# A change to a kernel

A Trainium2 kernel in Tile. Each change is traced through the code before it is run; then its result is given, and at the end why.

## The inputs

From the reference program:

~~~python
D_MODEL = 1024
BATCH = 1
SEQ = 2048
DEPTH = 1
HEAD_DIM = 64
D_MIX = D_MODEL
RG_WIDTH = 3 * D_MIX // 8
HG_WIDTH = 3 * D_MIX // 8
SC_WIDTH = D_MIX - RG_WIDTH - HG_WIDTH
RG_HEADS = RG_WIDTH // HEAD_DIM
HG_HEADS = HG_WIDTH // HEAD_DIM
RG_CONV = 4
SC_CONV = 3
FFN_CONV = 3
RG_C = 8.0
HG_CHUNK = 64
D_FF = 2816
PLE_DIM = 256
EPS = 1e-6
PROJ_SIZES = [RG_WIDTH, RG_WIDTH,
              HG_WIDTH, HG_WIDTH, HG_WIDTH, HG_WIDTH,
              SC_WIDTH, SC_WIDTH, SC_WIDTH]
N_PROJ = sum(PROJ_SIZES)
PROJ_SPLITS = [int(s) for s in np.cumsum(PROJ_SIZES)[:-1]]
kernel_name = 'hymba_style_rglru_hgrn2_shortconv_hybrid'
_drawn_inputs = setup_inputs
def setup_inputs(seed: int = 0) -> dict:
    key = jax.random.key(seed)
    ks = jax.random.split(key, 24)
    n = jax.random.normal
    f32 = jnp.float32
    u = jax.random.uniform(ks[10], (DEPTH, RG_WIDTH), f32, 0.9, 0.999)
    a0 = u ** (1.0 / RG_C)
    rg_lambda = jnp.log(a0) - jnp.log1p(-a0)
    return {
        'x': n(ks[0], (BATCH, SEQ, D_MODEL), f32),
        'p': n(ks[1], (DEPTH, BATCH, SEQ, PLE_DIM), f32),
        'norm_mix_gain': 1.0 + 0.02 * n(ks[2], (DEPTH, D_MODEL), f32),
        'w_in': n(ks[3], (DEPTH, D_MODEL, N_PROJ), f32) * D_MODEL ** -0.5,
        'rg_conv_w': n(ks[4], (DEPTH, RG_CONV, RG_WIDTH), f32) * RG_CONV ** -0.5,
        'rg_conv_b': 0.01 * n(ks[5], (DEPTH, RG_WIDTH), f32),
        'rg_w_r': n(ks[6], (DEPTH, RG_HEADS, HEAD_DIM, HEAD_DIM), f32) * HEAD_DIM ** -0.5,
        'rg_b_r': 0.01 * n(ks[7], (DEPTH, RG_HEADS, HEAD_DIM), f32),
        'rg_w_i': n(ks[8], (DEPTH, RG_HEADS, HEAD_DIM, HEAD_DIM), f32) * HEAD_DIM ** -0.5,
        'rg_b_i': 0.01 * n(ks[9], (DEPTH, RG_HEADS, HEAD_DIM), f32),
        'rg_lambda': rg_lambda,
        'hg_lower_bounds': 0.1 * n(ks[11], (DEPTH, HG_WIDTH), f32),
        'sc_conv_w': n(ks[12], (DEPTH, SC_CONV, SC_WIDTH), f32) * SC_CONV ** -0.5,
        'mix_out_gain': 1.0 + 0.02 * n(ks[13], (DEPTH, D_MIX), f32),
        'w_out': n(ks[14], (DEPTH, D_MIX, D_MODEL), f32) * D_MIX ** -0.5,
        'norm_ffn_gain': 1.0 + 0.02 * n(ks[15], (DEPTH, D_MODEL), f32),
        'ffn_w_up': n(ks[16], (DEPTH, D_MODEL, 2 * D_FF), f32) * D_MODEL ** -0.5,
        'ffn_conv_w': n(ks[17], (DEPTH, FFN_CONV, 2 * D_FF), f32) * FFN_CONV ** -0.5,
        'ffn_w_down': n(ks[18], (DEPTH, D_FF, D_MODEL), f32) * D_FF ** -0.5,
        'ple_w_proj': n(ks[19], (DEPTH, PLE_DIM, D_MODEL), f32) * PLE_DIM ** -0.5,
        'ple_w_gate': n(ks[20], (DEPTH, D_MODEL, D_MODEL), f32) * D_MODEL ** -0.5,
        'final_norm_gain': 1.0 + 0.02 * n(ks[21], (D_MODEL,), f32),
    }
def setup_inputs(seed=0):
    import zlib
    import numpy as np
    out = dict(_drawn_inputs(seed))
    spreads = {}
    factors = {'rg_b_r': 23.712,
     'rg_b_i': 8.0,
     'mix_out_gain': 4.031,
     'norm_ffn_gain': 5.063,
     'final_norm_gain': 7.536}
    for name, (base, spread) in spreads.items():
        noise = np.random.default_rng([zlib.crc32(name.encode()), seed]).standard_normal(out[name].shape)
        drawn = base * np.exp(spread * noise) if base else spread * noise
        out[name] = __import__('jax').numpy.asarray(drawn.astype(out[name].dtype))
    for name, factor in factors.items():
        out[name] = (out[name] * factor).astype(out[name].dtype)
    return out
~~~

## The kernel

This version passes the check below.

~~~python
from contextlib import ExitStack
import numpy as np
import concourse.bass as bass
import concourse.tile as tile
from concourse import mybir
from concourse._compat import with_exitstack
F32 = mybir.dt.float32
F32R = mybir.dt.float32r
I32 = mybir.dt.int32
AF = mybir.ActivationFunctionType
ALU = mybir.AluOpType
AX = mybir.AxisListType
P = 128
SEQ = 2048
NH = 2
TH = SEQ // NH
CH = 512
NC = TH // CH
D = 1024
KD = D // P
DFF = 2816
NJ = DFF // P
PLE = 256
NP = PLE // P
EPS = 1e-6
C = 64
NL = 6
JG = 4
VCOLS = [("g1", 8), ("g2", 8), ("g3", 8), ("gm", 8), ("rcw", 12), ("rcb", 3), ("rbr", 3), ("rbi", 3),
         ("lam", 3), ("hlb", 3), ("scw", 6), ("fcw", 132)]
VOFF = {}
NV = 0
for _n, _w in VCOLS:
    VOFF[_n] = NV
    NV += _w
KIDENT, KONES, KBLK = 0, 128, 256
NK = 384
@with_exitstack
def trunk(ctx, tc, xT, pT, w_in, w_out, w_up, w_down, w_pp, w_pg, wr_bd, wi_bd, vecs, consts, masks, out):
    nc = tc.nc
    cp = ctx.enter_context(tc.tile_pool(name="cp", bufs=1))
    wp = ctx.enter_context(tc.tile_pool(name="wp", bufs=3))
    bp = ctx.enter_context(tc.tile_pool(name="bp", bufs=34))
    sp = ctx.enter_context(tc.tile_pool(name="sp", bufs=4))
    mm = ctx.enter_context(tc.tile_pool(name="mm", bufs=2, space=bass.MemoryType.PSUM))
    sm = ctx.enter_context(tc.tile_pool(name="sm", bufs=4, space=bass.MemoryType.PSUM))
    ACT = nc.scalar.activation
    TT = nc.vector.tensor_tensor
    TS = nc.vector.tensor_scalar
    STT = nc.vector.scalar_tensor_tensor
    MUL, ADD, SUB = ALU.mult, ALU.add, ALU.subtract
    MM = nc.tensor.matmul
    uid = [0]
    def nm(s):
        uid[0] += 1
        return f"{s}_{uid[0]}"
    def t4(name="t4", dt=F32):
        return bp.tile([P, TH], dt, tag="b", name=nm(name))
    def split_chunk(src, name):
        t = t4(name, F32R)
        split(t[:, :CH], t[:, CH:], src)
        return t
    def t2(name="t2"):
        return sp.tile([P, CH], F32, tag="t2", name=nm(name))
    def ps2(name="ps2"):
        return mm.tile([P, TH], F32, tag="mm", name=nm(name))
    def ps1(n=CH, name="ps1"):
        return sm.tile([P, n], F32, tag="sm", name=nm(name))
    def cks(c):
        return slice(c * CH, (c + 1) * CH)
    wlist = []
    def ffn_order():
        ev = []
        groups = [list(range(j0, min(j0 + JG, NJ))) for j0 in range(0, NJ, JG)]
        for gi, js in enumerate(groups):
            for i, j in enumerate(js):
                ev.append(("up", j, None))
                if gi > 0 and i == (0 if gi < len(groups) - 1 else len(js) - 1):
                    ev.append(("down", gi - 1, groups[gi - 1]))
        ev.append(("down", len(groups) - 1, groups[-1]))
        return ev
    def kc(w):
        return w.rearrange("p k c -> p (k c)")
    IN_UNITS = [9, 6, 12, 15, 10, 7, 13, 16, 11, 8, 14, 17, 0, 3, 1, 4, 2, 5, 20, 22, 18, 21, 23, 19]
    for _ in range(NH):
        wlist += [kc(w_in[m]) for m in IN_UNITS]
        wlist += [kc(w_out[m]) for _ in range(NC) for m in range(KD)]
        for ev, i, js in ffn_order():
            if ev == "up":
                wlist += [kc(w_up[i]), kc(w_up[NJ + i])]
            else:
                per = KD // len(js)
                for m0 in range(0, KD, per):
                    wlist.append(w_down[m0 : m0 + per, :, js[0] : js[-1] + 1, :].rearrange("m p j c -> p m (j c)"))
        wlist += [kc(w_pg[m]) for _ in range(NC) for m in range(KD)]
    wq = []
    wpos = [0]
    def w_issue():
        if wpos[0] >= len(wlist):
            return
        src = wlist[wpos[0]]
        wpos[0] += 1
        w = wp.tile([P, 2, D], F32R, tag="w", name=nm("w"))
        raw = wp.tile([P, D], F32, tag="wr", name=nm("wr"), bufs=2)
        dst = raw
        if len(src.shape) == 3:
            dst = dst.rearrange("p (a b) -> p a b", b=src.shape[2])
        nc.sync.dma_start(dst, src)
        split(w[:, 0, :], w[:, 1, :], raw)
        wq.append(w)
    def w_next(ahead=2):
        while len(wq) <= ahead and wpos[0] < len(wlist):
            w_issue()
        return wq.pop(0)
    def split(hi, lo, src):
        ACT(hi, src, AF.Copy)
        TT(lo, src, hi.bitcast(F32), op=SUB)
    def wsl(w, k):
        return w[:, 0, k * P : (k + 1) * P], w[:, 1, k * P : (k + 1) * P]
    def mm3(ps, wk, rk, start, stop):
        MM(ps, wk[0], rk[0], start=start, stop=False)
        MM(ps, wk[0], rk[1], start=False, stop=False)
        MM(ps, wk[1], rk[0], start=False, stop=stop)
    def hsl(t):
        return t[:, :CH], t[:, CH:]
    def proj_gen(ps, w, hs, order=None, k0=0, k1=KD):
        order = order or list(range(KD))
        for i in range(k0, k1):
            k = order[i]
            mm3(ps, wsl(w, k), hsl(hs[k]), i == 0, i == len(order) - 1)
            yield
    def run(g):
        for _ in g:
            pass
    kt = cp.tile([P, NK], F32, name="kt")
    nc.scalar.dma_start(kt, consts)
    ident = kt[:, KIDENT : KIDENT + P]
    onecol = kt[:, KONES : KONES + 1]
    blk = kt[:, KBLK : KBLK + P]
    vt = cp.tile([P, NV], F32, name="vt")
    nc.scalar.dma_start(vt, vecs)
    def vec(name, i):
        o = VOFF[name] + i
        return vt[:, o : o + 1]
    epsc = cp.tile([P, 1], F32, name="epsc")
    nc.vector.memset(epsc, EPS)
    class Norm:
        def __init__(self):
            self.acc = None
        def add(self, src):
            sq = t2("sq")
            ACT(sq, src, AF.Square)
            if self.acc is None:
                self.acc = sq
            else:
                TT(self.acc, self.acc, sq, op=ADD)
        def rstd(self):
            pm = ps1(4, "pm")
            for t in range(4):
                MM(pm[:, t : t + 1], self.acc[:, t * P : (t + 1) * P], onecol, start=True, stop=True)
            v = sp.tile([P, 16], F32, tag="tiny", name=nm("v"), bufs=4)
            m, r, s, u = (v[:, 4 * i : 4 * i + 4] for i in range(4))
            TS(m, pm, 1.0 / D, EPS, op0=MUL, op1=ADD)
            ACT(s, m, AF.Sqrt)
            nc.vector.reciprocal(r, s)
            TT(u, r, r, op=MUL)
            TT(u, u, m, op=MUL)
            TS(u, u, -0.5, 1.5, op0=MUL, op1=ADD)
            TT(r, r, u, op=MUL)
            self.r = r
        def bcast(self):
            pr = ps1(name="pr")
            for t in range(4):
                MM(pr[:, t * P : (t + 1) * P], self.r[:, t : t + 1].to_broadcast([P, P]), ident, start=True, stop=True)
            return pr
    def head_norm(y, gain, scale=1.0):
        sq = t4("sqh")
        ACT(sq, y, AF.Square, scale=scale)
        yield
        for c in range(NC):
            pm = ps1(name="pmh")
            MM(pm, blk, sq[:, cks(c)], start=True, stop=True)
            ACT(sq[:, cks(c)], pm, AF.Ln, bias=epsc)
        ACT(sq, sq, AF.Exp, scale=-0.5)
        STT(y, y, gain, sq, op0=MUL, op1=MUL)
    ms = cp.tile([P, 64], F32, name="ms")
    nc.vector.memset(ms, 0.0)
    lam = vt[:, VOFF["lam"] : VOFF["lam"] + 3]
    c_neg, c_y, c_s, c_s2, c_p, nc8, pc8 = (ms[:, 3 * i : 3 * i + 3] for i in range(7))
    lbw, lbs, hlb, hom = (ms[:, 24 + 3 * i : 27 + 3 * i] for i in range(4))
    g8 = ms[:, 40:43]
    def derived():
        TS(c_neg, lam, -1.0, None, op0=MUL)
        TT(c_y, lam, c_neg, op=ALU.min)
        ACT(c_y, c_y, AF.Exp)
        hl = vt[:, VOFF["hlb"] : VOFF["hlb"] + 3]
        TT(lbw, hl, hl, op=SUB)
        ACT(lbw, lbw, AF.Exp)
        nc.vector.reciprocal(lbs, lbw)
        TT(lbw, lbw, lbs, op=MUL)
        TT(hlb, lbw, lbw, op=SUB)
        TS(hom, hlb, -1.0, 1.0, op0=MUL, op1=ADD)
        TS(c_s, c_y, 2.0, None, op0=ADD)
        nc.vector.reciprocal(c_s2, c_s)
        TT(c_s, c_y, c_s2, op=MUL)
        TT(c_s2, c_s, c_s, op=MUL)
        nc.vector.memset(c_p, 1.0 / 17)
        for i in (15, 13, 11, 9, 7, 5, 3, 1):
            TT(c_p, c_p, c_s2, op=MUL)
            TS(c_p, c_p, 1.0 / i, None, op0=ADD)
        TT(c_p, c_p, c_s, op=MUL)
        TS(c_neg, c_neg, 0.0, None, op0=ALU.max)
        STT(c_p, c_p, 2.0, c_neg, op0=MUL, op1=ADD)
        TS(pc8, c_p, 8.0, None, op0=MUL)
        TS(nc8, c_p, -8.0, None, op0=MUL)
        TS(g8, vt[:, VOFF["gm"] + 3 : VOFF["gm"] + 6], 0.125, None, op0=MUL)
    rgw = cp.tile([P, 2, 3, P], F32, name="rgw")
    mk = cp.tile([P, NL, C], I32, name="mk")
    utail = cp.tile([P, 3, 3], F32, name="utail")
    ctail = cp.tile([P, 2, 2], F32, name="ctail")
    ftail = cp.tile([P, 2 * NJ, 2], F32, name="ftail")
    hcar = cp.tile([P, 3], F32, name="hcar")
    scar = cp.tile([P, 3, C], F32, name="scar")
    def conv(dst, src, taps, bias, tail, first, last):
        n = len(taps)
        if bias is None:
            ACT(dst, src, AF.Copy, scale=taps[0])
        else:
            ACT(dst, src, AF.Identity, scale=taps[0], bias=bias)
        for d in range(1, n):
            STT(dst[:, d:TH], src[:, 0 : TH - d], taps[d], dst[:, d:TH], op0=MUL, op1=ADD)
            if not first:
                STT(dst[:, 0:d], tail[:, n - 1 - d : n - 1], taps[d], dst[:, 0:d], op0=MUL, op1=ADD)
        if not last:
            nc.vector.tensor_copy(tail, src[:, TH - n + 1 : TH])
    def h_apply(hf, c, pr, xs=None):
        ts = []
        for k in range(KD):
            s = t2("hx")
            if xs is None:
                nc.gpsimd.dma_start(s, xT[k, :, hf * TH + c * CH : hf * TH + (c + 1) * CH])
            STT(s, xs[k][:, cks(c)] if xs else s, vec("g1", k), pr, op0=MUL, op1=MUL)
            ts.append(split_chunk(s, "h"))
        return ts
    def stats_stream(hf, c):
        n = Norm()
        for k in range(KD):
            s = t2("xs")
            nc.gpsimd.dma_start(s, xT[k, :, hf * TH + c * CH : hf * TH + (c + 1) * CH])
            ACT(s, s, AF.Square)
            if n.acc is None:
                n.acc = s
            else:
                TT(n.acc, n.acc, s, op=ADD)
        n.rstd()
        return n
    h = [None] * NC
    xs = [t4("x0") for _ in range(KD)]
    for c in range(NC):
        for k in range(KD):
            (nc.scalar if k % 2 else nc.gpsimd).dma_start(xs[k][:, cks(c)], xT[k, :, cks(c)])
    for c in range(NC):
        n = Norm()
        for k in range(KD):
            n.add(xs[k][:, cks(c)])
        n.rstd()
        h[c] = h_apply(0, c, n.bcast(), xs)
    derived()
    nc.scalar.dma_start(mk, masks)
    nc.scalar.dma_start(rgw[:, 0], wr_bd)
    nc.scalar.dma_start(rgw[:, 1], wi_bd)
    nc.vector.memset(hcar, 0.0)
    nc.vector.memset(scar, 0.0)
    for hf in range(NH):
        first, last = hf == 0, hf == NH - 1
        T0 = hf * TH
        mx = tc.alloc_tile_pool(name=f"mx{hf}", bufs=1)
        accs, qzs = [], []
        for i in range(NC):
            t = mx.tile([P, 8, P], F32, name=nm("acc"))
            nc.gpsimd.memset(t, 0.0)
            accs.append(t)
        for i in range(2):
            t = mx.tile([P, 8, 2, C], F32, name=nm("qz"))
            nc.gpsimd.memset(t, 0.0)
            qzs.append(t)
        y = [None] * KD
        z = {}
        def hg_f(j, ps):
            f, K = t4("f"), t4("K")
            ACT(f, ps, AF.Sigmoid)
            TS(f, f, hom[:, j : j + 1], hlb[:, j : j + 1], op0=MUL, op1=ADD)
            TS(K, f, -1.0, 1.0, op0=MUL, op1=ADD)
            T = t4("T")
            tl = [f]
            o = 0
            for l in range(NL):
                n = TH >> (l + 1)
                src = tl[-1].rearrange("p (n two) -> p n two", two=2)
                dst = T[:, o : o + n]
                TT(dst, src[:, :, 0], src[:, :, 1], op=MUL)
                tl.append(dst)
                o += n
            z["K", j], z["T", j] = K, tl
        def hg_q(j, ps):
            Q, dv = t4("Q"), t4("dv")
            ACT(Q, ps, AF.Silu)
            TT(dv, Q, z["K", j], op=MUL)
            TT(Q, Q, z["T", j][0], op=MUL)
            z["Q", j], z["dv", j] = Q, dv
        def hg_v(j, ps):
            v = t4("v")
            ACT(v, ps, AF.Copy)
            z["v", j] = v
        def hg_g(j, ps):
            sg = t4("sg")
            ACT(sg, ps, AF.Silu)
            z["sg", j] = sg
        def rg_u(j, ps):
            u = t4("u")
            conv(u, ps, [vec("rcw", j * 4 + 3 - d) for d in range(4)], vec("rcb", j), utail[:, j, :], first, last)
            z["u", j] = u
        def rg_g(j, ps):
            g = t4("ge")
            ACT(g, ps, AF.Gelu_apprx_tanh)
            z["ge", j] = g
        def sc_c(j, ps):
            cc = t4("cc")
            ACT(cc, ps, AF.Copy)
            z["cc", j] = cc
        def sc_v(j, ps):
            cc, yt = z["cc", j], t4("ysc")
            TT(cc, cc, ps, op=MUL)
            conv(yt, cc, [vec("scw", j * 3 + 2 - d) for d in range(3)], None, ctail[:, j, :], first, last)
            z["y", j] = yt
        def sc_b(j, ps):
            TT(z["y", j], z["y", j], ps, op=MUL)
        EVAC = [(9, hg_f), (6, hg_q), (12, hg_v), (15, hg_g), (0, rg_u), (3, rg_g), (20, sc_c), (22, sc_v), (18, sc_b)]
        def evac(m, ps):
            for b0, fn in EVAC:
                if b0 <= m < b0 + (3 if b0 < 18 else 2):
                    fn(m - b0, ps)
        done = [0]
        def gemm():
            ws, pss = [w_next(), w_next()], [ps2("pz"), ps2("pz")]
            for c in range(NC):
                for i in range(2):
                    yield from proj_gen(pss[i][:, cks(c)], ws[i], h[c])
                    if c == NC - 1:
                        evac(IN_UNITS[i], pss[i])
                        done[0] += 1
            for m in IN_UNITS[2:]:
                w, ps = w_next(), ps2("pz")
                for c in range(NC):
                    yield from proj_gen(ps[:, cks(c)], w, h[c])
                evac(m, ps)
                done[0] += 1
        G = gemm()
        def fill(n):
            for _ in range(n):
                if next(G, 1) == 1:
                    return
        def fill_to(units):
            while done[0] < units and next(G, 1) is None:
                pass
        def weave(chain, units, steps):
            quanta = (units - done[0]) * NC * KD
            i = 0
            for _ in chain:
                i += 1
                fill(max(0, round(quanta * i / steps) - round(quanta * (i - 1) / steps)))
            fill_to(units)
        def hg_chain(j):
            K, Q, dv, v, tl = (z[n, j] for n in ("K", "Q", "dv", "v", "T"))
            for c in range(NC):
                pd = ps1(name="pd")
                MM(pd, blk, dv[:, cks(c)], start=True, stop=True)
                STT(dv[:, cks(c)], v[:, cks(c)], 64.0, pd, op0=MUL, op1=MUL)
            for l in range(NL):
                hb = 1 << l
                n = TH // (2 * hb)
                qz = qzs[l % 2]
                Kv = K.rearrange("p (n two h) -> p n two h", two=2, h=hb)
                Qv = Q.rearrange("p (n two h) -> p n two h", two=2, h=hb)
                Tv = tl[l].rearrange("p (n two) -> p n two", two=2)
                for hd in range(2):
                    rows = slice(hd * C, (hd + 1) * C)
                    ACT(qz[rows, :, hd, :].rearrange("p a (n h) -> p a n h", h=hb),
                        Q[rows, :].rearrange("p (a n two h) -> p a n two h", a=8, two=2, h=hb)[:, :, :, 1, :], AF.Copy)
                TT(Qv[:, :, 1, :], Qv[:, :, 1, :], Tv[:, :, 0:1].to_broadcast([P, n, hb]), op=MUL)
                yield
                pls = []
                for c in range(NC):
                    pl = ps1(name="pl")
                    for t in range(4):
                        tk = c * CH + t * P
                        MM(pl[:, t * P : (t + 1) * P], K[:, tk : tk + P], qz[:, c * 4 + t].rearrange("p a b -> p (a b)"),
                           start=True, stop=True)
                    pls.append(pl)
                TT(Kv[:, :, 0, :], Kv[:, :, 0, :], Tv[:, :, 1:2].to_broadcast([P, n, hb]), op=MUL)
                for c in range(NC):
                    av = accs[c].rearrange("p a (n two h) -> p a n two h", two=2, h=hb)[:, :, :, 1, :]
                    mv = mk[:, l, :].rearrange("p (n h) -> p n h", h=hb)[:, None, :, :].to_broadcast([P, 8, C // hb, hb])
                    nc.vector.copy_predicated(av, mv, pls[c].rearrange("p (a n h) -> p a n h", a=8, h=hb))
            yield
            prevS = scar[:, j, :]
            for c in range(NC):
                vT, kT = t2("vT"), t2("kT")
                for src, dst in ((v, vT), (K, kT)):
                    pt = ps1(name="pt")
                    for t in range(4):
                        tk = c * CH + t * P
                        nc.tensor.transpose(pt[:, t * P : (t + 1) * P], src[:, tk : tk + P], ident)
                    ACT(dst, pt, AF.Copy)
                yield
                pu = [ps1(4 * C, "pu"), ps1(4 * C, "pu")]
                for n in range(8):
                    t, rows = n // 2, slice((n % 2) * C, (n % 2) * C + C)
                    for hd in range(2):
                        cols = slice(t * P + hd * C, t * P + (hd + 1) * C)
                        MM(pu[n % 2][hd * C : (hd + 1) * C, t * C : (t + 1) * C], kT[rows, cols], vT[rows, cols],
                           start=True, stop=True)
                S = mx.tile([P, 8, C], F32, tag="S", name=nm("S"), bufs=2)
                Sin = []
                for n in range(8):
                    Sin.append(prevS)
                    STT(S[:, n, :], prevS, tl[NL][:, c * 8 + n : c * 8 + n + 1],
                        pu[n % 2][:, (n // 2) * C : (n // 2 + 1) * C], op0=MUL, op1=ADD)
                    prevS = S[:, n, :]
                pi = ps1(name="pi")
                for t in range(4):
                    for hd in range(2):
                        MM(pi[hd * C : (hd + 1) * C, t * P : (t + 1) * P], vT[:, t * P + hd * C : t * P + (hd + 1) * C],
                           accs[c][:, t * 2 + hd, :], start=True, stop=True)
                TT(dv[:, cks(c)], dv[:, cks(c)], pi, op=ADD)
                yield
                po = ps1(name="po")
                for n in range(8):
                    for hd in range(2):
                        rows = slice(hd * C, (hd + 1) * C)
                        MM(po[rows, n * C : (n + 1) * C], Sin[n][rows, :],
                           Q[rows, c * CH + n * C : c * CH + (n + 1) * C], start=True, stop=True)
                TT(dv[:, cks(c)], dv[:, cks(c)], po, op=ADD)
            if not last:
                nc.vector.tensor_copy(scar[:, j, :], prevS)
            yield from head_norm(dv, g8[:, j : j + 1], 0.125)
            TT(dv, dv, z["sg", j], op=MUL)
            y[3 + j] = dv
        def rg_chain(j):
            u = z["u", j]
            gates = [t4("r"), t4("ig")]
            for c in range(NC):
                for gi, bname in ((0, "rbr"), (1, "rbi")):
                    pg = ps1(name="pg")
                    MM(pg, rgw[:, gi, j, :], u[:, cks(c)], start=True, stop=True)
                    ACT(gates[gi][:, cks(c)], pg, AF.Sigmoid, bias=vec(bname, j))
            r, ig = gates
            a = t4("a")
            ACT(a, r, AF.Exp, scale=nc8[:, j : j + 1])
            ACT(r, r, AF.Tanh, scale=pc8[:, j : j + 1])
            TT(u, u, ig, op=MUL)
            yield
            ACT(ig, a, AF.Square)
            STT(r, ig, 1.0, r, op0=ADD, op1=MUL)
            ACT(r, r, AF.Sqrt)
            TT(u, u, r, op=MUL)
            nc.vector.tensor_tensor_scan(u, a, u, 0.0 if first else hcar[:, j : j + 1], op0=MUL, op1=ADD)
            if not last:
                nc.vector.tensor_copy(hcar[:, j : j + 1], u[:, TH - 1 : TH])
            TT(u, u, z["ge", j], op=MUL)
            yield
            yield from head_norm(u, vec("gm", j))
            y[j] = u
        def sc_chain(j):
            yield
            yield from head_norm(z["y", j], vec("gm", 6 + j))
            y[6 + j] = z["y", j]
        fill_to(4)
        weave(hg_chain(0), 8, 12)
        weave(hg_chain(1), 12, 12)
        weave(hg_chain(2), 16, 12)
        weave(rg_chain(0), 18, 3)
        weave(rg_chain(1), 20, 3)
        weave(rg_chain(2), 22, 3)
        weave(sc_chain(0), 24, 2)
        mx.release()
        order = [3, 4, 5, 0, 1, 2, 6, 7]
        ys = [[None] * KD for _ in range(NC)]
        def ysplit(k):
            for c in range(NC):
                ys[c][k] = split_chunk(y[k][:, cks(c)], "ys")
        for k in order[:-1]:
            ysplit(k)
        x = [None] * KD
        h = [[None] * KD for _ in range(NC)]
        def out_evac(c, m, ps, n):
            xr = t2("xr")
            nc.gpsimd.dma_start(xr, xT[m, :, T0 + c * CH : T0 + (c + 1) * CH])
            if c == 0:
                x[m] = t4("x")
            TT(x[m][:, cks(c)], xr, ps, op=ADD)
            n.add(x[m][:, cks(c)])
        def h2_apply(c, pr):
            for k in range(KD):
                s = t2("h2x")
                STT(s, x[k][:, cks(c)], vec("g2", k), pr, op0=MUL, op1=MUL)
                h[c][k] = split_chunk(s, "h2")
                yield
        norms = [Norm(), Norm()]
        happ = iter(())
        for c in range(NC):
            for m0 in range(0, KD, 2):
                ps = ps2("po2")
                pr2 = [ps[:, cks(0)], ps[:, cks(1)]]
                if c == 0 and m0 == 0:
                    chain = sc_chain(1)
                    next(chain)
                    ws = [w_next(), w_next()]
                    g = [proj_gen(pr2[i], ws[i], [ys[c][k] or y[3] for k in range(KD)], order, 0, KD - 1) for i in range(2)]
                    next(chain)
                    run(g[0])
                    run(chain)
                    ysplit(7)
                    run(g[1])
                    for i in range(2):
                        run(proj_gen(pr2[i], ws[i], ys[c], order, KD - 1, KD))
                        out_evac(c, m0 + i, pr2[i], norms[c])
                else:
                    for i in range(2):
                        g = proj_gen(pr2[i], w_next(), ys[c], order)
                        for q, _ in enumerate(g):
                            if q % 4 == 1:
                                next(happ, None)
                        out_evac(c, m0 + i, pr2[i], norms[c])
                        if c == 1 and m0 == 0:
                            if i == 0:
                                norms[0].rstd()
                            else:
                                happ = h2_apply(0, norms[0].bcast())
        run(happ)
        ff = tc.alloc_tile_pool(name=f"ff{hf}", bufs=5)
        acts = {}
        def up(j, head=False):
            ms_ = (j, NJ + j)
            ws, pss = [None] * 2, [None] * 2
            gu = [None] * 2
            def cv(i):
                m = ms_[i]
                t = t4("gu") if i == 0 else ff.tile([P, TH], F32, tag="ff", name=nm("u"))
                conv(t, pss[i], [vec("fcw", m * 3 + 2 - d) for d in range(3)], None, ftail[:, m, :], first, last)
                gu[i] = t
            if head:
                for i in range(2):
                    ws[i], pss[i] = w_next(), ps2("pu2")
                run(proj_gen(pss[0][:, cks(0)], ws[0], h[0]))
                norms[1].rstd()
                run(proj_gen(pss[1][:, cks(0)], ws[1], h[0], None, 0, 4))
                run(h2_apply(1, norms[1].bcast()))
                run(proj_gen(pss[1][:, cks(0)], ws[1], h[0], None, 4, 8))
                for i in range(2):
                    run(proj_gen(pss[i][:, cks(1)], ws[i], h[1]))
                    cv(i)
            else:
                for i in range(2):
                    ws[i], pss[i] = w_next(), ps2("pu2")
                    for c in range(NC):
                        run(proj_gen(pss[i][:, cks(c)], ws[i], h[c]))
                    cv(i)
            g, u = gu
            ACT(g, g, AF.Silu)
            TT(g, g, u, op=MUL)
            hi, lo = t4("ahi", F32R), t4("alo", F32R)
            split(hi, lo, g)
            acts[j] = (hi, lo)
        xs = [[None] * KD for _ in range(NC)]
        def xsplit(c, k):
            xs[c][k] = split_chunk(x[k][:, cks(c)], "xs")
        def down_one(js, w, mi, m, c):
            n = len(js)
            ps = ps1(name="pdn")
            for i, j in enumerate(js):
                mm3(ps, wsl(w, mi * n + i), [a[:, cks(c)] for a in acts[j]], i == 0, i == n - 1)
            TT(x[m][:, cks(c)], x[m][:, cks(c)], ps, op=ADD)
        def down(js, end):
            per = KD // len(js)
            if not end:
                for m0 in range(0, KD, per):
                    w = w_next()
                    for mi in range(per):
                        for c in range(NC):
                            down_one(js, w, mi, m0 + mi, c)
            else:
                ws = [w_next() for _ in range(KD // per)]
                for c in range(NC):
                    for m in range(KD):
                        down_one(js, ws[m // per], m % per, m, c)
                        xsplit(c, m)
        evs = ffn_order()
        for i, (ev, k, js) in enumerate(evs):
            if ev == "up":
                up(k, i == 0)
            else:
                down(js, i == len(evs) - 1)
            if i == len(evs) // 2 and not last:
                nstats = [stats_stream(hf + 1, c) for c in range(NC)]
        ff.release()
        pws = []
        for i in range(2):
            raw, hi, lo = t4("pwr"), t4("pwh", F32R), t4("pwl", F32R)
            nc.sync.dma_start(raw.rearrange("p (m a) -> p m a", m=4), w_pp[4 * i : 4 * i + 4].rearrange("m p k c -> p m (k c)"))
            split(hi, lo, raw)
            pws.append((hi, lo))
        pps = []
        for c in range(NC):
            raw, hi, lo = t4("pr"), t4("ph", F32R), t4("pl", F32R)
            nc.gpsimd.dma_start(raw.rearrange("p (k t) -> p k t", k=NP), pT[:, :, T0 + c * CH : T0 + (c + 1) * CH].rearrange("k p t -> p k t"))
            split(hi, lo, raw)
            pps.append((hi, lo))
        def finish(c, n):
            pr = n.bcast()
            for m in range(KD):
                s = t2("o")
                STT(s, x[m][:, cks(c)], vec("g3", m), pr, op0=MUL, op1=MUL)
                nc.gpsimd.dma_start(out[m, :, T0 + c * CH : T0 + (c + 1) * CH], s)
        fnorm = [Norm(), Norm()]
        hn = [None] * NC
        for c in range(NC):
            for m in range(KD):
                pp = ps1(name="pp")
                for k in range(NP):
                    wk = [a[:, ((m % 4) * NP + k) * P : ((m % 4) * NP + k + 1) * P] for a in pws[m // 4]]
                    mm3(pp, wk, [a[:, cks(k)] for a in pps[c]], k == 0, k == NP - 1)
                ps = ps2("pgt")[:, :CH]
                run(proj_gen(ps, w_next(), xs[c]))
                g = t2("g")
                ACT(g, ps, AF.Sigmoid)
                TT(g, g, pp, op=MUL)
                TT(x[m][:, cks(c)], x[m][:, cks(c)], g, op=ADD)
                fnorm[c].add(x[m][:, cks(c)])
                if c == 1 and m == 0:
                    fnorm[0].rstd()
                if c == 1 and m == 1:
                    finish(0, fnorm[0])
                if c == 1 and m == 2 and not last:
                    hn[0] = h_apply(hf + 1, 0, nstats[0].bcast())
        if not last:
            hn[1] = h_apply(hf + 1, 1, nstats[1].bcast())
        fnorm[1].rstd()
        finish(1, fnorm[1])
        h = hn
def _tiles(w, nk):
    k, m = w.shape
    return np.ascontiguousarray(w.reshape(nk, P, m // P, P).transpose(2, 1, 0, 3))
def _cols(v):
    return v.reshape(-1, P).T
def _consts():
    k = np.zeros((P, NK), np.float32)
    k[:, KIDENT : KIDENT + P] = np.eye(P)
    k[:, KONES : KONES + P] = 1.0
    for i in range(2):
        k[i * 64 : i * 64 + 64, KBLK + i * 64 : KBLK + i * 64 + 64] = 1.0 / 64
    s = np.arange(P)[:, None]
    mk = np.zeros((P, NL, C), np.int32)
    for l in range(NL):
        hb = 1 << l
        i = np.arange(C)[None, :]
        t = (i // hb) * 2 * hb + hb + i % hb
        mk[:, l, :] = (s // (2 * hb) == t // (2 * hb)) & (s % (2 * hb) < hb)
    return k, mk
def kernel(**inputs):
    import concourse.bacc as _bacc
    from concourse.bass_utils import run_bass_kernel_spmd as _run
    a = {k: np.asarray(v) for k, v in inputs.items()}
    def blockdiag(w):
        o = np.zeros((P, 3, P), np.float32)
        for i in range(6):
            r = (i % 2) * 64
            o[r : r + 64, i // 2, r : r + 64] = w[0, i]
        return o
    def taps(w):
        n, c = w.shape
        return w.reshape(n, c // P, P).transpose(2, 1, 0).reshape(P, -1)
    parts = {
        "g1": _cols(a["norm_mix_gain"][0]), "g2": _cols(a["norm_ffn_gain"][0]), "g3": _cols(a["final_norm_gain"]),
        "gm": _cols(a["mix_out_gain"][0]), "rcw": taps(a["rg_conv_w"][0]), "rcb": _cols(a["rg_conv_b"][0]),
        "rbr": _cols(a["rg_b_r"][0].reshape(-1)), "rbi": _cols(a["rg_b_i"][0].reshape(-1)),
        "lam": _cols(a["rg_lambda"][0]), "hlb": _cols(a["hg_lower_bounds"][0]), "scw": taps(a["sc_conv_w"][0]),
        "fcw": taps(a["ffn_conv_w"][0]),
    }
    consts, masks = _consts()
    arrs = [
        ("xT", np.ascontiguousarray(a["x"][0].T).reshape(KD, P, SEQ)),
        ("pT", np.ascontiguousarray(a["p"][0, 0].T).reshape(NP, P, SEQ)),
        ("w_in", _tiles(a["w_in"][0], KD)),
        ("w_out", _tiles(a["w_out"][0], KD)),
        ("w_up", _tiles(a["ffn_w_up"][0], KD)),
        ("w_down", _tiles(a["ffn_w_down"][0], NJ)),
        ("w_pp", _tiles(a["ple_w_proj"][0], NP)),
        ("w_pg", _tiles(a["ple_w_gate"][0], KD)),
        ("wr_bd", blockdiag(a["rg_w_r"])),
        ("wi_bd", blockdiag(a["rg_w_i"])),
        ("vecs", np.ascontiguousarray(np.concatenate([parts[n] for n, _ in VCOLS], 1))),
        ("consts", consts),
        ("masks", masks),
    ]
    nc = _bacc.Bacc("TRN2", target_bir_lowering=False, num_devices=1)
    arrays, args = {}, []
    for n, v in arrs:
        arrays["in_" + n] = v
        args.append(nc.dram_tensor("in_" + n, v.shape, mybir.dt.from_np(v.dtype), kind="ExternalInput").ap())
    args.append(nc.dram_tensor("out_y", (KD, P, SEQ), F32, kind="ExternalOutput").ap())
    with tile.TileContext(nc) as tc:
        trunk(tc, *args)
    r = _run(nc, [arrays], core_ids=[0])
    o = r.results[0]["out_y"]
    return np.ascontiguousarray(o.reshape(D, SEQ).T).reshape(1, SEQ, D)
~~~

## The check

Each version is built for the chip and then run in the instruction-level simulator with its race detector on. The run must end, and the outputs must be finite and agree with the reference within bounds. A version can fail by a data race, a semaphore race, a deadlock, NaN or inf, wrong values, a read of memory that it has not written, or a refusal by the build. The simulator fills memory that was never written with NaN and refuses most reads of bytes that still belong to an earlier tile. Tile gives a tile its slot at its first write; tiles of one tag take their slots in the order in which the code first writes them, while other ready work may be reordered; a deadlock over slots is found when the kernel is built.

## Change 1, to the kernel above

~~~diff
--- before.py
+++ after.py
@@ -56,9 +56,9 @@
         return f"{s}_{uid[0]}"
     def t4(name="t4", dt=F32):
         return bp.tile([P, TH], dt, tag="b", name=nm(name))
-    def split_chunk(src, name):
+    def split_chunk(src, name, eng=None):
         t = t4(name, F32R)
-        split(t[:, :CH], t[:, CH:], src)
+        split(t[:, :CH], t[:, CH:], src, eng)
         return t
     def t2(name="t2"):
         return sp.tile([P, CH], F32, tag="t2", name=nm(name))
@@ -112,9 +112,9 @@
         while len(wq) <= ahead and wpos[0] < len(wlist):
             w_issue()
         return wq.pop(0)
-    def split(hi, lo, src):
+    def split(hi, lo, src, eng=None):
         ACT(hi, src, AF.Copy)
-        TT(lo, src, hi.bitcast(F32), op=SUB)
+        (eng or nc.vector).tensor_tensor(lo, src, hi.bitcast(F32), op=SUB)
     def wsl(w, k):
         return w[:, 0, k * P : (k + 1) * P], w[:, 1, k * P : (k + 1) * P]
     def mm3(ps, wk, rk, start, stop):
@@ -146,18 +146,20 @@
     nc.vector.memset(epsc, EPS)
     class Norm:
         def __init__(self):
-            self.acc = None
-        def add(self, src):
-            sq = t2("sq")
+            self.sqs = []
+        def add(self, src, last=False, big=False):
+            sq = t4("sq")[:, :CH] if big else t2("sq")
             ACT(sq, src, AF.Square)
-            if self.acc is None:
-                self.acc = sq
+            if self.sqs and not last:
+                TT(self.sqs[0], self.sqs[0], sq, op=ADD)
             else:
-                TT(self.acc, self.acc, sq, op=ADD)
+                self.sqs.append(sq)
         def rstd(self):
             pm = ps1(4, "pm")
+            n = len(self.sqs)
             for t in range(4):
-                MM(pm[:, t : t + 1], self.acc[:, t * P : (t + 1) * P], onecol, start=True, stop=True)
+                for i, sq in enumerate(self.sqs):
+                    MM(pm[:, t : t + 1], sq[:, t * P : (t + 1) * P], onecol, start=i == 0, stop=i == n - 1)
             v = sp.tile([P, 16], F32, tag="tiny", name=nm("v"), bufs=4)
             m, r, s, u = (v[:, 4 * i : 4 * i + 4] for i in range(4))
             TS(m, pm, 1.0 / D, EPS, op0=MUL, op1=ADD)
@@ -233,38 +235,43 @@
                 STT(dst[:, 0:d], tail[:, n - 1 - d : n - 1], taps[d], dst[:, 0:d], op0=MUL, op1=ADD)
         if not last:
             nc.vector.tensor_copy(tail, src[:, TH - n + 1 : TH])
-    def h_apply(hf, c, pr, xs=None):
-        ts = []
+    def h_apply(dst, xs, gain, pr, pool=()):
         for k in range(KD):
             s = t2("hx")
-            if xs is None:
-                nc.gpsimd.dma_start(s, xT[k, :, hf * TH + c * CH : hf * TH + (c + 1) * CH])
-            STT(s, xs[k][:, cks(c)] if xs else s, vec("g1", k), pr, op0=MUL, op1=MUL)
-            ts.append(split_chunk(s, "h"))
-        return ts
+            STT(s, xs[k], vec(gain, k), pr, op0=MUL, op1=MUL)
+            dst[k] = split_chunk(s, "h", nc.gpsimd if k in pool else None)
+            yield
     def stats_stream(hf, c):
         n = Norm()
         for k in range(KD):
             s = t2("xs")
             nc.gpsimd.dma_start(s, xT[k, :, hf * TH + c * CH : hf * TH + (c + 1) * CH])
-            ACT(s, s, AF.Square)
-            if n.acc is None:
-                n.acc = s
-            else:
-                TT(n.acc, n.acc, s, op=ADD)
+            n.add(s)
         n.rstd()
         return n
-    h = [None] * NC
-    xs = [t4("x0") for _ in range(KD)]
+    warm = cp.tile([P, 1], F32, name="warm")
+    ACT(warm, epsc, AF.Sqrt)
+    h = [[None] * KD for _ in range(NC)]
+    x0 = []
     for c in range(NC):
-        for k in range(KD):
-            (nc.scalar if k % 2 else nc.gpsimd).dma_start(xs[k][:, cks(c)], xT[k, :, cks(c)])
-    for c in range(NC):
-        n = Norm()
-        for k in range(KD):
-            n.add(xs[k][:, cks(c)])
-        n.rstd()
-        h[c] = h_apply(0, c, n.bcast(), xs)
+        ts = []
+        for k in range(0, KD, 2):
+            t = t4("x0")
+            (nc.scalar if k % 4 and not c else nc.sync).dma_start(
+                t.rearrange("p (k t) -> p k t", k=2), xT[k : k + 2, :, cks(c)].rearrange("k p t -> p k t"))
+            ts += [t[:, :CH], t[:, CH:]]
+        x0.append(ts)
+        if c == 0:
+            w_issue()
+    w_issue()
+    norms = [Norm(), Norm()]
+    for k in range(KD):
+        norms[0].add(x0[0][k], True, True)
+    norms[0].rstd()
+    for i, _ in enumerate(h_apply(h[0], x0[0], "g1", norms[0].bcast(), (1, 3, 5, 7))):
+        norms[1].add(x0[1][i], i == 7)
+    norms[1].rstd()
+    run(h_apply(h[1], x0[1], "g1", norms[1].bcast(), (1, 3, 5, 7)))
     derived()
     nc.scalar.dma_start(mk, masks)
     nc.scalar.dma_start(rgw[:, 0], wr_bd)
@@ -499,13 +506,9 @@
             if c == 0:
                 x[m] = t4("x")
             TT(x[m][:, cks(c)], xr, ps, op=ADD)
-            n.add(x[m][:, cks(c)])
-        def h2_apply(c, pr):
-            for k in range(KD):
-                s = t2("h2x")
-                STT(s, x[k][:, cks(c)], vec("g2", k), pr, op0=MUL, op1=MUL)
-                h[c][k] = split_chunk(s, "h2")
-                yield
+            n.add(x[m][:, cks(c)], m == KD - 1)
+        def h2_apply(c, pr, pool=()):
+            return h_apply(h[c], [x[k][:, cks(c)] for k in range(KD)], "g2", pr, pool)
         norms = [Norm(), Norm()]
         happ = iter(())
         for c in range(NC):
@@ -555,7 +558,7 @@
                 run(proj_gen(pss[0][:, cks(0)], ws[0], h[0]))
                 norms[1].rstd()
                 run(proj_gen(pss[1][:, cks(0)], ws[1], h[0], None, 0, 4))
-                run(h2_apply(1, norms[1].bcast()))
+                run(h2_apply(1, norms[1].bcast(), (1, 3, 5, 7)))
                 run(proj_gen(pss[1][:, cks(0)], ws[1], h[0], None, 4, 8))
                 for i in range(2):
                     run(proj_gen(pss[i][:, cks(1)], ws[i], h[1]))
@@ -604,49 +607,59 @@
             if i == len(evs) // 2 and not last:
                 nstats = [stats_stream(hf + 1, c) for c in range(NC)]
         ff.release()
+        pl = tc.alloc_tile_pool(name=f"pl{hf}", bufs=1)
         pws = []
         for i in range(2):
-            raw, hi, lo = t4("pwr"), t4("pwh", F32R), t4("pwl", F32R)
+            raw = wp.tile([P, D], F32, tag="wr", name=nm("wr"), bufs=2)
+            hi, lo = (pl.tile([P, D], F32R, name=nm("pw")) for _ in range(2))
             nc.sync.dma_start(raw.rearrange("p (m a) -> p m a", m=4), w_pp[4 * i : 4 * i + 4].rearrange("m p k c -> p m (k c)"))
             split(hi, lo, raw)
             pws.append((hi, lo))
-        pps = []
-        for c in range(NC):
-            raw, hi, lo = t4("pr"), t4("ph", F32R), t4("pl", F32R)
-            nc.gpsimd.dma_start(raw.rearrange("p (k t) -> p k t", k=NP), pT[:, :, T0 + c * CH : T0 + (c + 1) * CH].rearrange("k p t -> p k t"))
-            split(hi, lo, raw)
-            pps.append((hi, lo))
         def finish(c, n):
             pr = n.bcast()
             for m in range(KD):
-                s = t2("o")
+                s = pl.tile([P, CH], F32, tag="o", name=nm("o"), bufs=2)
                 STT(s, x[m][:, cks(c)], vec("g3", m), pr, op0=MUL, op1=MUL)
-                nc.gpsimd.dma_start(out[m, :, T0 + c * CH : T0 + (c + 1) * CH], s)
+                nc.sync.dma_start(out[m, :, T0 + c * CH : T0 + (c + 1) * CH], s)
+                yield
         fnorm = [Norm(), Norm()]
-        hn = [None] * NC
+        hn = [[None] * KD for _ in range(NC)]
+        todo = iter(())
         for c in range(NC):
+            raw, phi, plo = t4("pr"), t4("ph", F32R), t4("pl", F32R)
+            nc.sync.dma_start(raw.rearrange("p (k t) -> p k t", k=NP), pT[:, :, T0 + c * CH : T0 + (c + 1) * CH].rearrange("k p t -> p k t"))
+            split(phi, plo, raw)
+            if c == 1 and not last:
+                xn = []
+                for k in range(KD):
+                    t = t4("xn")
+                    nc.gpsimd.dma_start(t, xT[k, :, T0 + TH : T0 + 2 * TH])
+                    xn.append(t)
+                h0 = h_apply(hn[0], [t[:, cks(0)] for t in xn], "g1", nstats[0].bcast(), (1, 3, 5, 7))
             for m in range(KD):
                 pp = ps1(name="pp")
                 for k in range(NP):
                     wk = [a[:, ((m % 4) * NP + k) * P : ((m % 4) * NP + k + 1) * P] for a in pws[m // 4]]
-                    mm3(pp, wk, [a[:, cks(k)] for a in pps[c]], k == 0, k == NP - 1)
+                    mm3(pp, wk, (phi[:, cks(k)], plo[:, cks(k)]), k == 0, k == NP - 1)
                 ps = ps2("pgt")[:, :CH]
-                run(proj_gen(ps, w_next(), xs[c]))
+                for q, _ in enumerate(proj_gen(ps, w_next(), xs[c])):
+                    if q % 4 == 1:
+                        next(todo, None)
                 g = t2("g")
                 ACT(g, ps, AF.Sigmoid)
                 TT(g, g, pp, op=MUL)
                 TT(x[m][:, cks(c)], x[m][:, cks(c)], g, op=ADD)
-                fnorm[c].add(x[m][:, cks(c)])
+                fnorm[c].add(x[m][:, cks(c)], m == KD - 1)
                 if c == 1 and m == 0:
                     fnorm[0].rstd()
                 if c == 1 and m == 1:
-                    finish(0, fnorm[0])
-                if c == 1 and m == 2 and not last:
-                    hn[0] = h_apply(hf + 1, 0, nstats[0].bcast())
+                    todo = zip(finish(0, fnorm[0]), h0 if not last else range(99))
+        run(todo)
         if not last:
-            hn[1] = h_apply(hf + 1, 1, nstats[1].bcast())
+            run(h_apply(hn[1], [t[:, cks(1)] for t in xn], "g1", nstats[1].bcast(), (1, 3, 5, 7)))
         fnorm[1].rstd()
-        finish(1, fnorm[1])
+        run(finish(1, fnorm[1]))
+        pl.release()
         h = hn
 def _tiles(w, nk):
     k, m = w.shape
~~~

### Trace

1. The hunks in order.
   - `split`/`split_chunk` take an engine for the `lo` subtraction.
   - `Norm` holds a list `sqs`, with `last` and `big`. `rstd` accumulates several matmuls into each `pm` column.
   - `h_apply` becomes a generator over given inputs, with `pool` sending odd k to GpSimd. `stats_stream` uses `n.add`.
   - The start is rewritten: a `warm` tile, `x0` as 4 tiles of tag "b" per chunk, and two early `w_issue` calls.
   - `out_evac` passes `last`, and `h2_apply` wraps `h_apply`.
   - In the tail, a pool `pl` holds the `pw` tiles and tag "o". Raw weights use tag "wr", `pT` is loaded per chunk, `xn` is prefetched, `finish` is a generator, and `todo` weaves it with `h0`.

2. GpSimd operands. `(eng or nc.vector).tensor_tensor(lo, src, hi.bitcast(F32), op=SUB)` with `nc.gpsimd` reads `s` (tag t2, SBUF) and `t[:, :CH]` (SBUF), and writes `t[:, CH:]` (SBUF). The Trainium skill forbids GpSimd PSUM operands. `pr` is in PSUM, but only the STT on the Vector engine reads it, as that STT's single PSUM tensor. The ACT write of `hi` before the subtraction is a tile dependency, and Tile supplies the semaphore. The output dtype stays F32R, [128,512]. Operands are legal.

3. `rstd`. Does a later `start` destroy an earlier column? For t=0, i runs 0..n-1 into column 0, with start on i=0. Then t=1 starts and clears the bank's bits. The PSUM page of the Trainium skill says that only the bits are cleared, not the data, and column 0 is already complete. The groups run one after another, never open together. With n=8 (the big case), n=2 (with `last`) or n=1 (stats), every square is counted once: on the first add `sqs` is empty, so it appends; later adds sum into `sqs[0]`; the last appends. Sums are right.

4. The start, tag "b" (34 slots). x0 takes 8 tiles (2 chunks × 4), the big squares 8, h[0] 8, h[1] 8: 32 even if nothing were freed. The DMA view `t.rearrange("p (k t) -> p k t", k=2)` is [128,2,512], matching the rearranged `xT[k : k + 2, :, cks(c)]`. `ts` gets halves k and k+1 in order, so `x0[c][k]` is the right channel block. All of them are written before `norms[0].add` reads.

5. The start, tag t2 (4 slots). While `h_apply(h[0])` steps, `norms[1].add(x0[1][i], i == 7)` holds one accumulator, plus `hx` and a temporary square. After i=7 two are held, and `rstd` consumes them before the next `hx`. The enumeration yields 8 times, so all 8 blocks are added. At most 4 are live. `warm` reads `epsc`, which the memset wrote, and nothing reads `warm`.

6. Early `w_issue`: 2 entries are in `wq`. The first `w_next` issues until there are 3, then pops the first. Slots of "w" are 3, and the order in `wlist` is unchanged. `split`, defined lower in the function, is bound by then.

7. t2 in the output projection. `norms[0]` holds 2 after c=0. At c=1, m=0, `xr` is third and the square of `norms[1]` is fourth. `xr`'s last use precedes that square. Then `norms[0].rstd()` frees two. Afterwards 1 is held beside `xr`, `sq` and `hx`, all short-lived. At the end 2 are held while `run(happ)` uses `hx`. The question of a slot cycle closes, since each release stands earlier in code than the write that needs it.

8. `h2_apply` builds `[x[k][:, cks(c)] for k in range(KD)]` at the call. It is first called at c=1, m0=0, i=1; the c=0 pass has set every `x[m]`. The `up` head call comes after all of c=1 is written. `h[c]` is the list reassigned after `gemm` ended, because `fill_to(24)` has exhausted it. Names resolve.

9. Stats: accumulator, `xs` and `sq` make 3 t2 slots. "tiny" (4): nstats[0], nstats[1], fnorm[0], fnorm[1] make 4, which fits.

10. Space. `pl`: 4 × 4096 + 2 × 2048 = 20480 bytes. `ff`: 5 × 4096 = 20480. `mx`: 8192 + 8192 + 4096 = 20480. They are never open together: `ff.release()` precedes `pl`, and `pl.release()` precedes the next `mx`. Others: bp 139264, wp 24576 + 8192, t2 8192, tiny 256, cp about 8512 with `warm` (1536+800+32+256+3072+1536+64+32+352+32+768+32). The total is 209472, against about 208 KiB. It fits. The four `pw` tiles carry distinct names, as the two `acc` tiles of `mx` do with bufs=1.

11. Tail, tag "b". At c=0: x 8, xs 16, raw, phi, plo = 27. At c=1 `xs[0]` and the old phi/plo have had their last reads: x 8 + xs[1] 8 + three = 19, raw then goes (18), xn 8 gives 26, `hn[0]` 8 gives exactly 34. Is there a 35th? `pws` now lie in `pl`, the acts ended in the last `down`, and `h` ended with the last `up`. None. After the loop xs[1] and phi/plo go: x 8 + xn 8 + hn[0] 8 + hn[1] 8 = 32. Tight, but no cycle.

12. Tail, PSUM tag "sm" (4). `nstats[0].bcast()` runs when `h0` is made, so it holds 1 bank from the start of c=1. `finish`'s `pr` is allocated at its first `next`: 2 held. `pp`, with `pm` at m=0 before `finish` begins, rotates through the rest. No cycle.

13. Tail, t2: fnorm[0] holds 2 after c=0. At c=1, m=0, `g` is third and the square fourth, `g` already read, then `rstd` frees two. During m=2..5: one held, `g`, `hx`, `sq`. After the loop 2 are held with `hx`. Within four.

14. `todo`: each m from 2 takes two steps (q=1,5), and 12 steps cover 8. `zip` calls `finish` first; its ninth call stops after `h0` has completed all 8. In the last half `range(99)` only pads. So out is written for every m, and `hn[0]` is full. `xn` covers `T0 + TH : T0 + 2 * TH`, and cks(0) and cks(1) select the right chunks. `finish(0)` reads chunk 0 of x, final since c=0, while c=1 alters only cks(1).

15. "wr" is shared by raw `pw` loads and weight loads. Each raw is read by the `split` directly after it, so two slots suffice. The "o" tiles return after their DMA, which Tile waits for. On the sync queue, output DMAs wait on STTs whose inputs stand earlier in code.

16. No step leaves a fault. The riskiest new access is the eighth `hn[0]` tile taking the 34th "b" slot; the line moving weights to `pl.tile([P, D], F32R, ...)`, together with the last reads of `xs[0]` in c=0, closes it. The remaining doubt is the GpSimd subtraction writing F32R, which the Trainium skill does not discuss. The forecast is a pass.

Verdict before the run: it passes the check (chance of passing: 87 in 100).

### Result

The version passed the check.

## Why change 1 passed

A near version deadlocked:

~~~text
DeadlockException: Deadlock detected!
Tile sq_17_124 (needed by I-125, InstActivation from kernel.py::152) is waiting for a slot of tag 't2' of pool 'sp' (bufs=4); all of that tag's slots are held by sq_13_116, sq_14_118, sq_15_120, sq_16_122.
Tile wr_87_536 (needed by I-537, InstDMACopy from kernel.py::108) is waiting for a slot of tag 'wr' of pool 'wp' (bufs=2); all of that tag's slots are held by wr_74_360, wr_83_480.
Tile w_73_359 (needed by I-362, InstActivation from kernel.py::116) is waiting for a slot of tag 'w' of pool 'wp' (bufs=3); all of that tag's slots are held by w_11_111, w_5_98, w_71_354.
[cut]
~~~

From that version to this one:

~~~diff
--- before.py
+++ after.py
@@ -148,6 +148,6 @@
         def __init__(self):
             self.sqs = []
-        def add(self, src, last=False):
-            sq = t2("sq")
+        def add(self, src, last=False, big=False):
+            sq = t4("sq")[:, :CH] if big else t2("sq")
             ACT(sq, src, AF.Square)
             if self.sqs and not last:
@@ -267,5 +267,5 @@
     norms = [Norm(), Norm()]
     for k in range(KD):
-        norms[0].add(x0[0][k], True)
+        norms[0].add(x0[0][k], True, True)
     norms[0].rstd()
     for i, _ in enumerate(h_apply(h[0], x0[0], "g1", norms[0].bcast(), (1, 3, 5, 7))):
~~~

The easiest place to break is the first norm. `norms[0].add(x0[0][k], True, True)` passes `last=True` on all eight trips, so `if self.sqs and not last` is never true and each square is appended. All eight stay live until `norms[0].rstd()`, whose matmuls first read them.

Tag "t2" has four slots. The line `sq = t4("sq")[:, :CH] if big else t2("sq")` puts these squares in tag "b" instead, with 34 slots: 8 for `x0`, 8 squares, and 16 for both `h` lists make 32 even with nothing released.

The near version differs only by lacking `big` and the third argument. Its message shows the result: `sq_17_124`, needed by I-125, waits for a "t2" slot while `sq_13_116`, `sq_14_118`, `sq_15_120` and `sq_16_122` hold all four. The fifth square waits on four whose reader comes after the eighth. The `wr` and `w` waits in the same message are likely consequences: weights already issued wait for matmuls that need `h`.

The deciding rule, from the code and the message: tiles held until one later reader must not outnumber their tag's slots. Other calls set `last` only on the eighth square, so they hold at most two.

The trace in hindsight. The forecast was right. Step 4 decided it: "the big squares 8" are counted in tag "b", giving 32 of 34, and step 3 has the matching n=8. Neither step says that the same eight in "t2" would block at the fifth, which is what the near version's run shows. Step 16 names the 34th "b" slot as riskiest; that count, 8 + 8 + 2 + 8 + 8, recounts, and the pass agrees with it. The space total of 209472 bytes recounts too. One detail of step 7 is false, without harm: from c=1, m=2 the six remaining units take two steps of `happ` each, twelve for its eight, so `run(happ)` finds nothing left and uses no `hx` while the two squares are held. The result settles, for the checker, the doubt about the GpSimd subtraction writing F32R; the chip was not run.

To carry over. When a change replaces a running sum by a list of tiles consumed together later, count the entries the actual call arguments leave live against the slots of their tag. Here a flag passed as `True` on every trip made that eight against four.
